# A change to a kernel

A Trainium2 kernel in Tile. Each change is traced through the code before it is run; then its result is given, and at the end why.

## The inputs

From the reference program:

~~~python
D_MODEL = 1024
BATCH = 1
SEQ = 512
DEPTH = 2
DEC_BATCH = 8
DEC_SEQ = 16
PAST_LEN = 512
CHUNK = 64
Q_BLOCK = 128
EPS = 1e-6
NEG = -1e30
F_MIN = 1e-12
MLA_HEADS = 8
MLA_NOPE = 64
MLA_ROPE = 32
MLA_V = 64
MLA_Q_LORA = 384
MLA_KV_LORA = 256
ROPE_THETA = 10000.0
MLA_SCALE = (MLA_NOPE + MLA_ROPE) ** -0.5
HG_HEADS = 8
HG_DK = 64
HG_DV = 64
HG_BLOCK = 16
DF_HEADS = 8
DF_DH = 32
DF_DV = 2 * DF_DH
DF_SCALE = DF_DH ** -0.5
N_BRANCH = 3
BR_WIDTH = 512
D_FF = 2816
CONV_W = 3
IN_SIZES = (MLA_Q_LORA, MLA_KV_LORA, MLA_ROPE,
            HG_HEADS * HG_DK, HG_HEADS * HG_DK, HG_HEADS * HG_DV, HG_HEADS * HG_DV,
            DF_HEADS * 2 * DF_DH, DF_HEADS * 2 * DF_DH, DF_HEADS * DF_DV,
            N_BRANCH * D_MODEL)
IN_COLS = sum(IN_SIZES)
kernel_name = 'hybrid_stream_mla_hgrn2_diffattn'
~~~

The reference program's inputs, by name, type and shape:

~~~text
x_prompt: float32 [1, 512, 1024]
x_sample: float32 [8, 16, 1024]
cache_mla_ckv: float32 [2, 8, 512, 256]
cache_mla_krope: float32 [2, 8, 512, 32]
cache_diff_k: float32 [2, 8, 512, 8, 64]
cache_diff_v: float32 [2, 8, 512, 8, 64]
state_hgrn: float32 [2, 8, 8, 64, 64]
state_ffn_conv: float32 [2, 8, 2, 2816]
norm_mix_g: float32 [2, 1024]
w_in: float32 [2, 1024, 7328]
mla_q_norm_g: float32 [2, 384]
mla_w_uq: float32 [2, 384, 768]
mla_kv_norm_g: float32 [2, 256]
mla_w_ukv: float32 [2, 256, 1024]
hgrn_lb_logits: float32 [2, 512]
hgrn_norm_g: float32 [2, 64]
diff_lambda: float32 [2, 4, 32]
diff_norm_g: float32 [2, 64]
w_branch: float32 [2, 3, 512, 1024]
w_out: float32 [2, 1024, 1024]
norm_ffn_g: float32 [2, 1024]
ffn_w_up: float32 [2, 1024, 5632]
ffn_conv_w: float32 [2, 3, 2816]
ffn_conv_b: float32 [2, 2816]
ffn_w_down: float32 [2, 2816, 1024]
norm_final_g: float32 [1024]
~~~

## The kernel

This version passes the check below. Parts that the changes do not touch are left out, as marked.

~~~python
import math
from contextlib import ExitStack
import concourse.bass as bass
import concourse.tile as tile
from concourse import mybir
from concourse._compat import with_exitstack
F32 = mybir.dt.float32
F32R = mybir.dt.float32r
U8 = mybir.dt.uint8
AF = mybir.ActivationFunctionType
ALU = mybir.AluOpType
AX = mybir.AxisListType
# ... lines 13 to 16 left out
SEQ = 512
NB = 8
NS = 16
PAST = 512
# ... lines 21 to 26 stand in the diff
BIG = 2.0 ** 63
FF = 2816
NF = FF // 128
MLA_SCALE = 96 ** -0.5
DF_SCALE = 32 ** -0.5
C_QL, C_HQ, C_HF, C_HI, C_HG, C_DQ, C_DK, C_DV, C_G = 0, 672, 1184, 1696, 2208, 2720, 3232, 3744, 4256
LEVELS = (1, 2, 4, 8, 16, 32, 64)
@with_exitstack
def body(ctx: ExitStack, tc: tile.TileContext, i, o, depth=DEPTH):
    nc = tc.nc
    V, A, G, PE, SY = nc.vector, nc.scalar, nc.gpsimd, nc.tensor, nc.sync
    pool = ctx.enter_context(tc.tile_pool(name="sb", bufs=1))
# ... lines 39 to 48 stand in the diff
        return pool.tile(shape, dt, tag=tag, bufs=bufs or BUFS[tag], name=f"{tag}_{cnt[0]}")
    def P(tag, shape=(128, 512)):
        cnt[0] += 1
        return pp.tile(list(shape), F32, tag=tag, bufs=BUFS[tag], name=f"{tag}_{cnt[0]}")
    def C(name, shape, dt=F32, bufs=1):
        cnt[0] += 1
        return pool.tile(shape, dt, tag=name, bufs=bufs, name=f"{name}_{cnt[0]}")
    def S1(n=2):
        return T("st", [128, 16])
    ident = C("ident", [128, 128])
# ... lines 59 to 81 left out
    def copy(dst, src):
        flip[0] ^= 1
        if flip[0]:
            A.copy(dst, src)
        else:
            V.tensor_copy(dst, src)
# ... lines 88 to 114 left out
    def split(hi, lo, src):
        A.copy(hi, src)
        V.tensor_tensor(lo, src, hi.bitcast(F32), op=ALU.subtract)
    def wload(ap, k, n):
        raw = T("wr", [128, k, n])
        SY.dma_start(raw[:], ap)
        hi, lo = T("wh", [128, k, n], F32R), T("wl", [128, k, n], F32R)
        split(hi[:], lo[:], raw[:])
        return hi, lo
    def wload2(w, c0, n=256):
        w = w.rearrange("(k p) n -> p k n", p=128)
        return [wload(w[:, 4 * u:4 * u + 4, c0:c0 + n], 4, n) for u in range(2)]
    def mm3(out, pairs):
        n = len(pairs)
        for j, (a, b) in enumerate(pairs):
            PE.matmul(out, lhsT=a, rhs=b, start=(j == 0), stop=(j == n - 1))
# ... lines 131 to 133 left out
    def norm_T(xs, gsrc):
        xh = [T("xh", [128, 4, TOK], F32R) for _ in range(2)]
        xl = [T("xl", [128, 4, TOK], F32R) for _ in range(2)]
# ... lines 137 to 141 left out
        for t in range(NT):
# ... lines 143 to 148 left out
            for h in range(2):
# ... lines 150 to 154 left out
                pv = ps[:].rearrange("p (k n) -> p k n", k=4)
                hi = xh[h][:, :, t * 128:(t + 1) * 128]
                split(hi, xl[h][:, :, t * 128:(t + 1) * 128], pv)
        return xh, xl
    def projB(w, c0, xh, xl, evac, tag="mm"):
        for h in range(2):
            ps = P(tag)
            prs = []
            cs = slice(h * HT, (h + 1) * HT)
            for u in range(len(w)):
                hi, lo = w[u]
                for k in range(4):
                    a, b = hi[:, k, c0:c0 + 128], lo[:, k, c0:c0 + 128]
                    prs += [(a, xh[u][:, k, cs]), (a, xl[u][:, k, cs]), (b, xh[u][:, k, cs])]
            mm3(ps[:, :HT], prs)
            evac(h, ps[:, :HT])
    def projA(w, xh, xl, t, n, out):
        prs = []
        cs = slice(t * 128, (t + 1) * 128)
        for u in range(len(w)):
            hi, lo = w[u]
# ... lines 176 to 181 left out
    for l in range(depth):
        W_in = i["w_in"][l]
        lam_init = 0.8 - 0.6 * math.exp(-0.3 * l)
        def dst(pname, sname, t):
            if t < 4:
                return o[pname][l, 0].rearrange("t ... -> t (...)")[t * 128:(t + 1) * 128] if False else flat(o[pname][l, 0])[t * 128:(t + 1) * 128]
            a = o[sname][l]
            return flat2(a)
        def flat(a):
            return a if len(a.shape) == 2 else a.rearrange("t h d -> t (h d)")
# ... lines 192 to 198 stand in the diff
        xh, xl = norm_T(xs, i["norm_mix_g"][l])
        gqk = T("pd", [128, 640])
        SY.dma_start(gqk[:, 0:384], i["mla_q_norm_g"][l].partition_broadcast(128))
        SY.dma_start(gqk[:, 384:640], i["mla_kv_norm_g"][l].partition_broadcast(128))
        z = [T("mx", [128, 640]) for _ in range(NT)]
        krt = [C("krt", [128, 96], bufs=NT) for _ in range(NT)]
        for u, c0 in enumerate((0, 256, 416)):
            w = wload2(W_in, C_QL + c0)
            for t in range(NT):
                ps = P("mm")
                projA(w, xh, xl, t, 256, ps[:, :256])
                if u < 2:
                    copy(z[t][:, u * 256:(u + 1) * 256], ps[:, :256])
                else:
# ... lines 213 to 224 stand in the diff
            A.activation(junk[:, :384], z[t][:, 0:384], AF.Square, scale=384 ** -0.5, accum_out=st[:, 0:1])
            A.activation(junk[:, :256], z[t][:, 384:640], AF.Square, scale=256 ** -0.5, accum_out=st[:, 1:2])
            rstd(st[:, 2:4], st[:, 0:2], 1)
            if t < 4:
# ... lines 229 to 232 left out
            SY.dma_start(dst("p_ckv", "s_ckv", t), cv[:])
            if t < 4:
                ps = P("tp")
                for k in range(2):
# ... lines 237 to 243 stand in the diff
            V.tensor_tensor(kr[:, 64:96], rt[:, 0:32], rt[:, 32:64], op=ALU.add)
            G.memset(kr[:, 0:64], 0.0)
            SY.dma_start(dst("p_krope", "s_krope", t), kr[:, 64:96])
            ql = T("t", [128, 384])
            V.scalar_tensor_tensor(ql[:], z[t][:, 0:384], st[:, 2:3], gqk[:, 0:384], op0=ALU.mult, op1=ALU.mult)
            ps = P("tp")
            for k in range(3):
# ... lines 251 to 269 stand in the diff
                    qn = qns[:, hf * 256:(hf + 1) * 256].rearrange("p (h d) -> p h d", d=64)
                    qr = qt[:, :, 64:96]
                A.copy(qn, pq[:, :, 0:64])
                ra = T("a", [128, 4, 64])
                V.tensor_tensor(ra[:, :, 0:32], pq[:, :, 64:96], rope[:, 0, t][:, None, :].to_broadcast([128, 4, 32]), op=ALU.mult)
# ... lines 275 to 278 left out
                if t < 4:
                    for h in range(4):
                        PE.transpose(ps[:96, h * 128:(h + 1) * 128], qt[:, h], ident[:])
                    q = T("pd", [96, 4, 128])
                    A.activation(q[:], ps[:96].rearrange("p (h n) -> p h n", h=4), AF.Copy, scale=MLA_SCALE)
                    qT[t, hf] = q
                else:
# ... lines 286 to 293 stand in the diff
        for p in range(4):
            PE.transpose(ps[:, p * 128:(p + 1) * 128], qns[:, p * 128:(p + 1) * 128], ident[:])
        qn_s = T("t", [128, 4, 128])
        A.activation(qn_s[:], ps[:].rearrange("p (h n) -> p h n", h=4), AF.Copy, scale=MLA_SCALE)
        ps = P("tp")
        for k in range(2):
            PE.transpose(ps[:, k * 128:(k + 1) * 128], ckv4[:, k * 128:(k + 1) * 128], ident[:])
# ... lines 301 to 308 stand in the diff
            PE.transpose(ps[:96, t * 128:(t + 1) * 128], krt[t][:], ident[:])
        V.tensor_copy(krT[64:96], ps[64:96])
        w_ukv = i["mla_w_ukv"][l].rearrange("(k p) n -> p k n", p=128)
        KT = [T("mx", [96, 512]) for _ in range(8)]
        vtok = [T("pd", [128, 512]) for _ in range(4)]
        wuv = [T("pd", [128, 2, 4, 64]) for _ in range(2)]
        wuk = [T("a", [128, 2, 2, 128]) for _ in range(2)]
        for f in range(2):
# ... lines 317 to 321 left out
            hi, lo = T("wh", [128, 2, 2, 256], F32R), T("wl", [128, 2, 2, 256], F32R)
# ... lines 323 to 335 left out
            for t in range(4):
                ps = P("mm")
                cs = slice(t * 128, (t + 1) * 128)
                mm3(ps[:, :256], [pr for k in range(2) for pr in (
                    (ckh[:, k, cs], hi[:, 1, k]), (ckl[:, k, cs], hi[:, 1, k]),
                    (ckh[:, k, cs], lo[:, 1, k]))])
# ... lines 342 to 348 stand in the diff
                for p in range(4):
                    PE.matmul(ps[:, p * 128:(p + 1) * 128], lhsT=wuk[p // 2][hh * 64:(hh + 1) * 64, p % 2, k],
# ... lines 351 to 425 stand in the diff
            tp = P("tp")
            for kt in range(4):
                PE.transpose(tp[:, kt * 128:(kt + 1) * 128], e[:, kt * 128:(kt + 1) * 128], ident[:])
            copy(at[:, :512], tp[:])
# ... lines 430 to 432 left out
            ov = P("ov")
# ... lines 434 to 438 left out
            for k in range(2):
                copy(ola[:, k, :, b], ov[:, k * 128:(k + 1) * 128].rearrange("p (h n) -> p h n", h=8))
        ov = P("ov")
        for h in range(8):
            for k in range(2):
                PE.matmul(ov[:, h * 64:(h + 1) * 64], lhsT=ola[:, k, h], rhs=wuv[h // 4][:, k, h % 4],
# ... lines 445 to 452 stand in the diff
        V.tensor_tensor(dl[:, 0], dl[:, 0], dl[:, 1], op=ALU.mult)
        V.tensor_tensor(dl[:, 2], dl[:, 2], dl[:, 3], op=ALU.mult)
        V.tensor_reduce(lam[:, 0:1], dl[:, 0], axis=AX.X, op=ALU.add)
        V.tensor_reduce(lam[:, 1:2], dl[:, 2], axis=AX.X, op=ALU.add)
        A.activation(lam[:, 2:4], lam[:, 0:2], AF.Exp)
        V.tensor_tensor(lam[:, 4:5], lam[:, 3:4], lam[:, 2:3], op=ALU.subtract)
        V.tensor_scalar(lam[:, 5:6], lam[:, 4:5], -lam_init, None, op0=ALU.add)
        nlam = lam[:, 5:6]
        gd = C("gd", [128, 1])
        gh = C("gh", [128, 1])
        for hh in range(2):
            SY.dma_start(gd[hh * 64:(hh + 1) * 64], i["diff_norm_g"][l][:, None])
# ... lines 465 to 484 stand in the diff
            for t in range(NT):
                ps = P("mm")
                projA(w, xh, xl, t, 256, ps[:, :256])
# ... lines 488 to 528 stand in the diff
                        PE.transpose(tp[:, k * 128:(k + 1) * 128], e[0][:, k * 128:(k + 1) * 128], ident[:])
                    at = T("a", [128, 512])
                    A.copy(at[:, :nk], tp[:, :nk])
                    for k in range(q + 1):
                        PE.matmul(ov[:, q * 128 + hh * 64:q * 128 + (hh + 1) * 64], lhsT=at[:, k * 128:(k + 1) * 128],
                                  rhs=dv[k][:, blk * 128 + hh * 64:blk * 128 + (hh + 1) * 64], start=(k == 0), stop=(k == q))
            on = T("t", [128, 512])
            headnorm(on[:].rearrange("p (h d) -> p h d", d=64), ov[:], 8, S1())
# ... lines 537 to 553 stand in the diff
                b = bh * 4 + b4
                kc = [T("pd", [128, 512]) for _ in range(4)]
                vc = [T("pd", [128, 512]) for _ in range(4)]
                for kt in range(4):
# ... lines 558 to 590 stand in the diff
                for kt in range(4):
                    PE.transpose(tp[:, kt * 128:(kt + 1) * 128], e[0][:, kt * 128:(kt + 1) * 128], ident[:])
                copy(at[:, :512], tp[:])
                tp = P("tp")
                PE.transpose(tp[:, :128], e[0][:, 512:640], ident[:])
                copy(at[:, 512:640], tp[:, :128])
                for blk in range(4):
                    for kt in range(5):
                        vv = vc[kt] if kt < 4 else dv[4]
                        PE.matmul(ov[32 * blk:32 * blk + 32, b4 * 128:(b4 + 1) * 128],
                                  lhsT=at[:, kt * 128 + 32 * blk:kt * 128 + 32 * blk + 32],
                                  rhs=vv[:, blk * 128:(blk + 1) * 128], start=(kt == 0), stop=(kt == 4),
                                  tile_position=(0, 32 * blk))
# ... lines 604 to 612 left out
            V.tensor_tensor(on[:], ov[:].rearrange("p (b d) -> p b d", b=4), bc(st[:, 12:16], 128), op=ALU.mult)
            tp = P("tp")
            tv = tp[:].rearrange("p (k h b n) -> p k h b n", k=4, h=2, b=4)
            for b4 in range(4):
                PE.transpose(tv[:, :, :, b4, :], on[:, b4], ident[:])
# ... lines 618 to 629 stand in the diff
                wg = wload2(W_in, C_G + n * D + u * 256)
# ... lines 631 to 637 stand in the diff
                    if first:
                        mx[blk] = T("mx", [128, TOK])
                    def ev2(h, ps):
                        cs = slice(h * HT, (h + 1) * HT)
                        V.scalar_tensor_tensor(mx[blk][:, cs] if first else sg[:, cs], sg[:, cs], 1.0, ps, op0=ALU.add, op1=ALU.mult)
                    projB([w], c * 128, [ohh], [oll], ev2)
                    if not first:
                        G.tensor_tensor(mx[blk][:], mx[blk][:], sg[:], op=ALU.add)
        mix(0, True, False)
        hv_, hg_ = [T("pd", [128, 512]) for _ in range(NT)], [T("pd", [128, 512]) for _ in range(NT)]
        for u in range(2):
            w = wload2(W_in, C_HI + u * 256)
            for t in range(NT):
                ps = P("mm")
                projA(w, xh, xl, t, 256, ps[:, :256])
                copy(hv_[t][:, u * 256:(u + 1) * 256], ps[:, :256])
        for u in range(2):
            w = wload2(W_in, C_HG + u * 256)
            for t in range(NT):
                ps = P("mm")
                projA(w, xh, xl, t, 256, ps[:, :256])
# ... lines 659 to 665 stand in the diff
            for c in range(2):
                q = T("pd", [128, TOK])
                qs.append(q)
                def evq(h, ps):
                    s = q[:, h * HT:(h + 1) * HT]
# ... lines 671 to 674 left out
            for c in range(2):
                p = 2 * u + c
                q = qs[c]
                k, Pt, X = T("pd", [128, TOK]), T("pd", [128, TOK]), T("pd", [128, TOK])
# ... lines 679 to 698 left out
                at = [T("a", [128, NT, 128]) for _ in range(2)]
# ... lines 700 to 702 left out
                for li, H in enumerate(LEVELS):
# ... lines 704 to 706 left out
                    E = T("e", [128, TOK])
                    ev4, pv, xv, qv, kv4 = v4(E), v4(Pt), v4(X), v4(q), v4(k)
                    A.activation(ev4[:, :, 1], pv[:, :, 1], AF.Exp)
                    V.tensor_tensor(ev4[:, :, 1], ev4[:, :, 1], qv[:, :, 1], op=ALU.mult)
                    if H == 1:
                        G.tensor_copy(ev4[:, :, 0], kv4[:, :, 0])
                    else:
# ... lines 714 to 730 stand in the diff
                A.activation(X[:], X[:], AF.Exp)
                V.tensor_tensor(q[:], q[:], Pt[:], op=ALU.mult)
                V.tensor_tensor(k[:], k[:], X[:], op=ALU.mult)
                kt_ = T("e", [128, NT, 128])
# ... lines 735 to 741 left out
                ov = P("ov")
                S = None
                for t in range(4):
                    if t:
                        PE.matmul(ov[:, t * 128:(t + 1) * 128], lhsT=q[:, t * 128:(t + 1) * 128], rhs=S[:], start=True, stop=False)
                    for hh in range(2):
                        hs = slice(hh * 64, (hh + 1) * 64)
# ... lines 749 to 751 left out
                    sp = P("tp")
                    PE.matmul(sp[:, :128], lhsT=kt_[:, t], rhs=hv_[t][:, p * 128:(p + 1) * 128], start=True, stop=True)
                    Sn = Sbd[t % 2]
                    for hh in range(2):
                        hs = slice(hh * 64, (hh + 1) * 64)
# ... lines 757 to 764 left out
                def fin(ovp, cols, n):
# ... lines 766 to 768 left out
                    tp = P("tp")
                    for t in range(n):
                        tt = t if n == 4 else 4
# ... lines 772 to 783 stand in the diff
                        PE.matmul(ip[hs, b * NS:(b + 1) * NS], lhsT=S0[hs, b], rhs=q[hs, 512 + b * NS:528 + b * NS],
                                  start=True, stop=True)
                isb = T("t", [128, 128])
                copy(isb[:], ip[:, :128])
                ov = P("ov")
                for hh in range(2):
                    hs = slice(hh * 64, (hh + 1) * 64)
                    PE.matmul(ov[:, hs], lhsT=at[hh][:, 4], rhs=hv_[4][:, p * 128 + hh * 64:p * 128 + (hh + 1) * 64],
# ... lines 792 to 798 stand in the diff
                    G.tensor_tensor(vb[:], hv_[4][:, p * 128 + hh * 64:p * 128 + (hh + 1) * 64][:, None, :].to_broadcast([128, NB, 64]),
                                    bc(bsel[:], 64), op=ALU.mult)
                    PE.matmul(sp[hs], lhsT=kt_[:, 4, hs], rhs=vb[:].rearrange("p b d -> p (b d)"), start=True, stop=True)
                tot = Pt[:, 512:640].rearrange("p (b n) -> p b n", n=NS)[:, :, NS - 1]
                V.tensor_tensor(S0[:], S0[:], bc(tot, 64), op=ALU.mult)
# ... lines 804 to 810 stand in the diff
        ml = [T("xl", [128, 4, TOK], F32R) for _ in range(2)]
        for blk in range(8):
# ... lines 813 to 819 stand in the diff
                SY.dma_start(x2[h][:, 4], i["x_sample"][:, :, h * 512:(h + 1) * 512].rearrange("b t d -> (b t) d"))
            else:
                SY.dma_start(x2[h][:], xpark[h])
        for u in range(4):
            w = wload2(i["w_out"][l], u * 256)
# ... lines 825 to 829 left out
        xh, xl = norm_T(x2, i["norm_ffn_g"][l])
        cw = T("pd", [128, NF, 20])
        for g in range(6):
            n = min(512, FF - g * 512)
            row = T("t", [20, 512])
            cs = slice(g * 512, g * 512 + n)
# ... lines 836 to 846 left out
        for u in range(NF // 2):
# ... lines 848 to 873 left out
            wv = wload2(up, FF + u * 256)
            for c in range(2):
# ... lines 876 to 880 left out
                def evv(h, ps):
                    if h == 0:
                        V.scalar_tensor_tensor(md[:, :HT], cc[:, 2:2 + HT], 0.5, ps, op0=ALU.mult, op1=ALU.mult)
                    else:
# ... lines 885 to 891 stand in the diff
            for k in range(n):
                PE.transpose(tp[:18, k * 128:(k + 1) * 128], cvo[:, 4 * g + k], ident[:])
            row = T("t", [18, 512])
            copy(row[:, :n * 128], tp[:18, :n * 128])
            cs = slice(g * 512, g * 512 + n * 128)
            SY.dma_start(o["p_conv"][l, 0, :, cs], row[0:2, :n * 128])
# ... lines 898 to 905 stand in the diff
                for k in range(n):
                    split(hi[:, k], lo[:, k], mid[4 * g + k][:])
                for kp in range(n // 2):
                    wh, wl = wload(dn[:, 4 * g + 2 * kp:4 * g + 2 * kp + 2, s * 512:(s + 1) * 512], 2, 512)
                    for t in range(NT):
                        cs = slice(t * 128, (t + 1) * 128)
# ... lines 912 to 920 left out
        xs = x2
# ... lines 922 to 930 left out
    for t in range(NT):
        st = S1()
# ... lines 933 to 937 left out
        for h in range(2):
            V.scalar_tensor_tensor(xs[h][:, t], xs[h][:, t], st[:, 3:4], gb[h][:], op0=ALU.mult, op1=ALU.mult)
            hs = slice(h * 512, (h + 1) * 512)
# ... lines 941 to 965 left out
    for li, H in enumerate(LEVELS):
        tp = np.arange(64)
        t = (tp // H) * 2 * H + H + tp % H
        masks[:, li] = (t[None, :] // (2 * H) == s[:, None] // (2 * H)) & ((s[:, None] // H) % 2 == 0)
    hh = (s // 16) % 2
# ... lines 971 to 992 left out
~~~

## The check

Each version is built for the chip and then run in the instruction-level simulator with its race detector on. The run must end, and the outputs must be finite and agree with the reference within bounds. A version can fail by a data race, a semaphore race, a deadlock, NaN or inf, wrong values, a read of memory that it has not written, or a refusal by the build. The simulator fills memory that was never written with NaN and refuses most reads of bytes that still belong to an earlier tile. Tile gives a tile its slot at its first write; tiles of one tag take their slots in the order in which the code first writes them, while other ready work may be reordered; a deadlock over slots is found when the kernel is built.

## Change 1, to the kernel above

~~~diff
--- before.py
+++ after.py
@@ -21,6 +21,7 @@
 TOK = SEQ + NB * NS
 NT = TOK // 128
 HT = TOK // 2
+TUNE = {}
 EPS = 1e-6
 F_MIN = 1e-12
 NEG = -1e30
@@ -39,10 +40,11 @@
     pp = ctx.enter_context(tc.tile_pool(name="ps", bufs=1, space=PSUM))
     dp = ctx.enter_context(tc.tile_pool(name="dr", bufs=1, space=DRAM))
     BUFS = {
-        "wr": 2, "wh": 3, "wl": 3, "xh": 2, "xl": 2, "oh": 2, "ol": 2,
-        "mx": 8, "pd": 18, "e": 4, "a": 2, "t": 2, "st": 12,
-        "mm": 2, "sc": 2, "tp": 1, "ov": 1,
+        "wr": 2, "wh": 3, "wl": 3, "xh": 2, "xl": 2, "ob": 3,
+        "mx": 8, "pd": 16, "g": 2, "e": 5, "a": 3, "t": 2, "st": 12,
+        "mm": 2, "sc": 3, "tp": 2, "ov": 1,
     }
+    BUFS.update(TUNE)
     cnt = [0]
     def T(tag, shape, dt=F32, bufs=None):
         cnt[0] += 1
@@ -192,7 +194,7 @@
         def flat2(a):
             return a.rearrange("b t d -> (b t) d") if len(a.shape) == 3 else a.rearrange("b t h d -> (b t) (h d)")
         if l == 0:
-            xs = [T("oh", [128, NT, 512]) for _ in range(2)]
+            xs = [T("ob", [128, NT, 512]) for _ in range(2)]
             for h in range(2):
                 SY.dma_start(xs[h][:, 0:4], i["x_prompt"][0, :, h * 512:(h + 1) * 512].rearrange("(t p) d -> p t d", p=128))
                 SY.dma_start(xs[h][:, 4], i["x_sample"][:, :, h * 512:(h + 1) * 512].rearrange("b t d -> (b t) d"))
@@ -213,12 +215,14 @@
                     copy(z[t][:, 512:640], ps[:, 96:224])
                     V.tensor_copy(krt[t][:, 0:32], ps[:, 224:256])
         w_uq = i["mla_w_uq"][l].rearrange("(k p) n -> p k n", p=128)
-        uq = [wload(w_uq[:, :, c * 256:(c + 1) * 256], 3, 256) for c in range(3)]
+        uq = [wload(w_uq[:, :, c * 384:(c + 1) * 384], 3, 384) for c in range(2)]
         oT = {}
         qT = {}
-        qr_s = []
-        ckh = T("oh", [128, 2, 512], F32R)
-        ckl = T("ol", [128, 2, 512], F32R)
+        qab_t = T("ob", [128, 2560])
+        qab = qab_t[:, :2048].rearrange("p (k b h n) -> p k b h n", k=2, b=NB, h=8)
+        qr_s = [qab_t[32 * bq:32 * bq + 32, 2048:].rearrange("p (b h n) -> p b h n", b=4, h=8) for bq in range(2)]
+        ckh = T("ob", [128, 2, 512], F32R)
+        ckl = T("ob", [128, 2, 512], F32R)
         for t in range(NT):
             st = S1()
             junk = T("t", [128, 512])
@@ -237,7 +241,7 @@
                     PE.transpose(ps[:, k * 128:(k + 1) * 128], cv[:, k * 128:(k + 1) * 128], ident[:])
                 split(ckh[:, :, t * 128:(t + 1) * 128], ckl[:, :, t * 128:(t + 1) * 128], ps[:, :256].rearrange("p (k n) -> p k n", k=2))
             kr = krt[t]
-            rt = S2 = C("krs", [128, 64], bufs=2)
+            rt = S2 = C("krs", [128, 64])
             V.tensor_tensor(rt[:, 0:32], kr[:, 0:32], rope[:, 0, t], op=ALU.mult)
             V.tensor_tensor(rt[:, 32:48], kr[:, 16:32], rope[:, 1, t, 0:16], op=ALU.mult)
             V.tensor_tensor(rt[:, 48:64], kr[:, 0:16], rope[:, 1, t, 16:32], op=ALU.mult)
@@ -251,19 +255,17 @@
                 PE.transpose(ps[:, k * 128:(k + 1) * 128], ql[:, k * 128:(k + 1) * 128], ident[:])
             qlh, qll = T("e", [128, 3, 128], F32R), T("e", [128, 3, 128], F32R)
             split(qlh[:], qll[:], ps[:, :384].rearrange("p (k n) -> p k n", k=3))
-            uqp = P("sc", (128, 2, 512))
-            for c in range(3):
+            uqp = [P("mm") for _ in range(2)]
+            for c in range(2):
                 hi, lo = uq[c]
-                dstp = uqp[:, 0, c * 256:(c + 1) * 256] if c < 2 else uqp[:, 1, 0:256]
-                mm3(dstp, [pr for k in range(3) for pr in (
+                mm3(uqp[c][:, :384], [pr for k in range(3) for pr in (
                     (qlh[:, k], hi[:, k]), (qll[:, k], hi[:, k]), (qlh[:, k], lo[:, k]))])
-            uqf = uqp[:].rearrange("p a n -> p (a n)")[:, :768].rearrange("p (h d) -> p h d", d=96)
             if t == 4:
                 qns = T("t", [128, 512])
             for hf in range(2):
                 qb = T("e", [128, 4, 96])
                 qt = qb[:]
-                pq = uqf[:, 4 * hf:4 * hf + 4]
+                pq = uqp[hf][:, :384].rearrange("p (h d) -> p h d", d=96)
                 if t < 4:
                     qn, qr = qt[:, :, 0:64], qt[:, :, 64:96]
                 else:
@@ -286,8 +288,6 @@
                     for h in range(4):
                         PE.transpose(ps[:32, h * 128:(h + 1) * 128], qr[:, h], ident[:])
                     for bq in range(2):
-                        if hf == 0:
-                            qr_s.append(T("pd", [32, 4, 8, NS]))
                         A.activation(qr_s[bq][:, :, 4 * hf:4 * hf + 4].rearrange("p b h n -> p h b n"),
                                      ps[:32].rearrange("p (h b n) -> p h b n", h=4, b=NB)[:, :, 4 * bq:4 * bq + 4], AF.Copy, scale=MLA_SCALE)
         ps = P("tp")
@@ -301,8 +301,9 @@
         PE.transpose(ps[:32, 256:384], krt[4][:, 64:96], ident[:])
         ckn = C("ckn", [128, 2, 128])
         copy(ckn[:], ps[:, :256].rearrange("p (k n) -> p k n", k=2))
-        krn = C("krn", [32, 128])
-        copy(krn[:], ps[:32, 256:384])
+        krn = C("krn", [64, 128])
+        copy(krn[0:32], ps[:32, 256:384])
+        copy(krn[32:64], ps[:32, 256:384])
         krT = T("pd", [96, 512])
         ps = P("tp")
         for t in range(4):
@@ -342,7 +343,6 @@
                 copy(vtok[t][:, f * 256:(f + 1) * 256], ps[:, :256])
         for h in range(8):
             SY.dma_start(KT[h][64:96], krT[64:96])
-        qab = T("oh", [128, 2, NB, 8, NS])
         for k in range(2):
             for hh in range(2):
                 ps = P("mm")
@@ -351,75 +351,78 @@
                               rhs=qn_s[hh * 64:(hh + 1) * 64, p], start=True, stop=True)
                 copy(qab[:, k].rearrange("p b (h two) n -> p h two b n", two=2)[:, :, hh],
                      ps[:].rearrange("p (h b n) -> p h b n", h=4, b=NB))
-        oah, oal = T("oh", [128, 4, TOK], F32R), T("ol", [128, 4, TOK], F32R)
-        def put_T(dh, dl, cols, tok):
+        oa = T("ob", [128, 4, TOK])
+        def put_T(dst_, cols, tok):
             ps = P("tp")
             for k in range(4):
                 PE.transpose(ps[:, k * 128:(k + 1) * 128], tok[:, k * 128:(k + 1) * 128], ident[:])
-            split(dh[:, :, cols], dl[:, :, cols], ps[:].rearrange("p (k n) -> p k n", k=4))
+            copy(dst_[:, :, cols], ps[:].rearrange("p (k n) -> p k n", k=4))
         for q in range(4):
             nk = (q + 1) * 128
             ov = P("ov")
             rs = S1()
-            for pr in range(4):
-                sc = P("sc", (128, 2, 512))
-                for j in range(2):
-                    h = 2 * pr + j
-                    PE.matmul(sc[:, j, :nk], lhsT=qT[q, h // 4][:, h % 4], rhs=KT[h][:, :nk], start=True, stop=True)
-                V.memset(sc[0:64, :, nk - 64:nk], NEG)
+            for h in range(8):
+                sc = P("sc")
+                PE.matmul(sc[:, :nk], lhsT=qT[q, h // 4][:, h % 4], rhs=KT[h][:, :nk], start=True, stop=True)
+                V.memset(sc[0:64, nk - 64:nk], NEG)
                 st = S1()
-                V.tensor_reduce(st[:, 0:2], sc[:, :, :nk], axis=AX.X, op=ALU.max, negate=True)
-                for j in range(2):
-                    h = 2 * pr + j
-                    e = T("e", [128, 512])
-                    A.activation(e[:, :nk], sc[:, j, :nk], AF.Exp, bias=st[:, j:j + 1], accum_out=rs[:, h:h + 1])
-                    tp = P("tp")
-                    for k in range(q + 1):
-                        PE.transpose(tp[:, k * 128:(k + 1) * 128], e[:, k * 128:(k + 1) * 128], ident[:])
-                    at = T("a", [128, 512])
-                    copy(at[:, :nk], tp[:, :nk])
-                    for k in range(q + 1):
-                        PE.matmul(ov[:, h * 64:(h + 1) * 64], lhsT=at[:, k * 128:(k + 1) * 128],
-                                  rhs=vtok[k][:, h * 64:(h + 1) * 64], start=(k == 0), stop=(k == q))
+                V.tensor_reduce(st[:, 0:1], sc[:, :nk], axis=AX.X, op=ALU.max, negate=True)
+                e = T("e", [128, 512])
+                A.activation(e[:, :nk], sc[:, :nk], AF.Exp, bias=st[:, 0:1], accum_out=rs[:, h:h + 1])
+                tp = P("tp")
+                for k in range(q + 1):
+                    PE.transpose(tp[:, k * 128:(k + 1) * 128], e[:, k * 128:(k + 1) * 128], ident[:])
+                at = T("a", [128, 512])
+                copy(at[:, :nk], tp[:, :nk])
+                for k in range(q + 1):
+                    PE.matmul(ov[:, h * 64:(h + 1) * 64], lhsT=at[:, k * 128:(k + 1) * 128],
+                              rhs=vtok[k][:, h * 64:(h + 1) * 64], start=(k == 0), stop=(k == q))
             V.reciprocal(rs[:, 8:16], rs[:, 0:8])
             ot = T("t", [128, 512])
             V.tensor_tensor(ot[:].rearrange("p (h d) -> p h d", h=8), ov[:].rearrange("p (h d) -> p h d", h=8),
                             bc(rs[:, 8:16], 64), op=ALU.mult)
-            put_T(oah, oal, slice(q * 128, (q + 1) * 128), ot)
-        ola = T("ol", [128, 2, 8, NB, NS])
+            put_T(oa, slice(q * 128, (q + 1) * 128), ot)
+        ola = T("ob", [128, 2, 8, NB, NS])
+        ps = P("tp")
         for b in range(NB):
+            for k in range(2):
+                PE.matmul(ps[:, b * NS:(b + 1) * NS], lhsT=qab[:, k, b], rhs=ckn[:, k, b * NS:(b + 1) * NS], start=(k == 0), stop=False)
+            p0 = 32 * (b // 4)
+            PE.matmul(ps[:, b * NS:(b + 1) * NS], lhsT=qr_s[b // 4][:, b % 4], rhs=krn[p0:p0 + 32, b * NS:(b + 1) * NS], start=False, stop=True)
+        snew = C("snew", [128, NB, NS])
+        V.tensor_copy(snew[:], ps[:, :128].rearrange("p (b n) -> p b n", b=NB))
+        smx = C("smx", [128, NB])
+        V.tensor_reduce(smx[:], snew[:], axis=AX.X, op=ALU.max)
+        for b in range(NB):
+            p0 = 32 * (b // 4)
             kv = [T("pd", [128, 2, 256]) for _ in range(2)]
             kr = C("krc", [128, 4, 32], bufs=2)
             for u in range(2):
                 SY.dma_start(kv[u][:], i["cache_mla_ckv"][l, b, u * 256:(u + 1) * 256].rearrange("(k p) d -> p k d", p=128))
             SY.dma_start(kr[:], i["cache_mla_krope"][l, b].rearrange("(k p) d -> p k d", p=128))
-            cT = [T("pd", [128, 528]) for _ in range(2)]
+            cT = [T("pd", [128, 512]) for _ in range(2)]
             for k in range(2):
                 ps = P("tp")
                 for kt in range(4):
                     PE.transpose(ps[:, kt * 128:(kt + 1) * 128], kv[kt // 2][:, kt % 2, k * 128:(k + 1) * 128], ident[:])
-                copy(cT[k][:, :512], ps[:])
-                G.tensor_copy(cT[k][:, 512:528], ckn[:, k, b * NS:(b + 1) * NS])
-            rT = T("pd", [32, 528])
+                copy(cT[k][:], ps[:])
+            rT = T("t", [64, 512])
             ps = P("tp")
             for kt in range(4):
                 PE.transpose(ps[:32, kt * 128:(kt + 1) * 128], kr[:, kt], ident[:])
-            copy(rT[:, :512], ps[:32])
-            G.tensor_copy(rT[:, 512:528], krn[:, b * NS:(b + 1) * NS])
-            sc = P("sc", (128, 2, 512))
-            for hv in range(2):
-                cs = slice(hv * 264, (hv + 1) * 264)
-                for k in range(2):
-                    PE.matmul(sc[:, hv, :264], lhsT=qab[:, k, b], rhs=cT[k][:, cs], start=(k == 0), stop=False)
-                PE.matmul(sc[:, hv, :264], lhsT=qr_s[b // 4][:, b % 4], rhs=rT[:, cs], start=False, stop=True)
+            copy(rT[p0:p0 + 32], ps[:32])
+            sc = P("sc")
+            for k in range(2):
+                PE.matmul(sc[:], lhsT=qab[:, k, b], rhs=cT[k][:], start=(k == 0), stop=False)
+            PE.matmul(sc[:], lhsT=qr_s[b // 4][:, b % 4], rhs=rT[p0:p0 + 32], start=False, stop=True)
             st = S1()
-            V.tensor_reduce(st[:, 0:1], sc[:, :, :264], axis=AX.XY, op=ALU.max, negate=True)
+            V.tensor_reduce(st[:, 6:7], sc[:], axis=AX.X, op=ALU.max)
+            V.tensor_scalar(st[:, 0:1], st[:, 6:7], smx[:, b:b + 1], -1.0, op0=ALU.max, op1=ALU.mult)
             e = T("e", [128, 640])
             G.memset(e[:, 512:640], 0.0)
-            A.activation(e[:, 0:264], sc[:, 0, :264], AF.Exp, bias=st[:, 0:1], accum_out=st[:, 1:2])
-            A.activation(e[:, 264:512], sc[:, 1, :248], AF.Exp, bias=st[:, 0:1], accum_out=st[:, 2:3])
-            A.activation(e[:, 512 + b * NS:528 + b * NS], sc[:, 1, 248:264], AF.Exp, bias=st[:, 0:1], accum_out=st[:, 3:4])
-            V.tensor_reduce(st[:, 4:5], st[:, 1:4], axis=AX.X, op=ALU.add)
+            A.activation(e[:, 0:512], sc[:], AF.Exp, bias=st[:, 0:1], accum_out=st[:, 1:2])
+            A.activation(e[:, 512 + b * NS:528 + b * NS], snew[:, b], AF.Exp, bias=st[:, 0:1], accum_out=st[:, 2:3])
+            V.tensor_tensor(st[:, 4:5], st[:, 1:2], st[:, 2:3], op=ALU.add)
             V.reciprocal(st[:, 5:6], st[:, 4:5])
             V.tensor_scalar(e[:], e[:], st[:, 5:6], None, op0=ALU.mult)
             at = T("a", [128, 640])
@@ -445,8 +448,8 @@
                           start=(k == 0), stop=(k == 1))
         ot = T("t", [128, 512])
         copy(ot[:], ov[:])
-        put_T(oah, oal, slice(512, 640), ot)
-        oT[0] = (oah, oal)
+        put_T(oa, slice(512, 640), ot)
+        oT[0] = oa
         lam = C("lam", [128, 8])
         dl = C("dl", [128, 4, 32])
         SY.dma_start(dl[:], i["diff_lambda"][l].partition_broadcast(128))
@@ -465,20 +468,6 @@
             SY.dma_start(gh[hh * 64:(hh + 1) * 64], i["hgrn_norm_g"][l][:, None])
         V.tensor_scalar(gh[:], gh[:], 0.5, None, op0=ALU.mult)
         V.tensor_scalar(gd[:], gd[:], 1.0 - lam_init, None, op0=ALU.mult)
-        dqT = [T("pd", [128, TOK]) for _ in range(4)]
-        dkT = [T("pd", [128, TOK]) for _ in range(4)]
-        for u in range(2):
-            w = wload2(W_in, C_DQ + u * 256)
-            for c in range(2):
-                def ev(h, ps, blk=2 * u + c):
-                    A.activation(dqT[blk][:, h * HT:(h + 1) * HT], ps, AF.Copy, scale=DF_SCALE)
-                projB(w, c * 128, xh, xl, ev)
-        for u in range(2):
-            w = wload2(W_in, C_DK + u * 256)
-            for c in range(2):
-                def ev(h, ps, blk=2 * u + c):
-                    copy(dkT[blk][:, h * HT:(h + 1) * HT], ps)
-                projB(w, c * 128, xh, xl, ev)
         dv = [T("pd", [128, 512]) for _ in range(NT)]
         for u in range(2):
             w = wload2(W_in, C_DV + u * 256)
@@ -488,41 +477,67 @@
                 copy(dv[t][:, u * 256:(u + 1) * 256], ps[:, :256])
         for t in range(NT):
             SY.dma_start(dst("p_dv", "s_dv", t), dv[t][:])
-            ps = P("tp")
-            for blk in range(4):
-                PE.transpose(ps[:, blk * 128:(blk + 1) * 128], dkT[blk][:, t * 128:(t + 1) * 128], ident[:])
-            kt_ = T("t", [128, 512])
-            copy(kt_[:], ps[:])
-            SY.dma_start(dst("p_dk", "s_dk", t), kt_[:])
-        och, ocl = T("oh", [128, 4, TOK], F32R), T("ol", [128, 4, TOK], F32R)
+        dqT, dkT = [None] * 4, [None] * 4
+        dkn = T("pd", [128, 4, 128])
+        Qz = [T("pd", [128, 2, NB, 2, NS]) for _ in range(4)]
+        def c_inproj(u):
+            w = wload2(W_in, C_DQ + u * 256)
+            for c in range(2):
+                blk = 2 * u + c
+                dqT[blk] = T("pd", [128, TOK])
+                def ev(h, ps):
+                    A.activation(dqT[blk][:, h * HT:(h + 1) * HT], ps, AF.Copy, scale=DF_SCALE)
+                projB(w, c * 128, xh, xl, ev)
+            w = wload2(W_in, C_DK + u * 256)
+            for c in range(2):
+                blk = 2 * u + c
+                dkT[blk] = T("pd", [128, TOK])
+                def ev(h, ps):
+                    copy(dkT[blk][:, h * HT:(h + 1) * HT], ps)
+                projB(w, c * 128, xh, xl, ev)
+            for blk in (2 * u, 2 * u + 1):
+                G.memset(Qz[blk][:].rearrange("p j b h n -> p (j b h n)"), 0.0)
+                for hh in range(2):
+                    for j in range(2):
+                        p0 = hh * 64 + j * 32
+                        G.tensor_copy(Qz[blk][p0:p0 + 32, j, :, hh], dqT[blk][p0:p0 + 32, 512:640].rearrange("p (b n) -> p b n", b=NB))
+                G.tensor_copy(dkn[:, blk], dkT[blk][:, 512:640])
+        def c_kout(u):
+            for t in range(NT):
+                ps = P("tp")
+                for c in range(2):
+                    PE.transpose(ps[:, c * 128:(c + 1) * 128], dkT[2 * u + c][:, t * 128:(t + 1) * 128], ident[:])
+                kt_ = T("t", [128, 256])
+                copy(kt_[:], ps[:, :256])
+                SY.dma_start(dst("p_dk", "s_dk", t)[:, u * 256:(u + 1) * 256], kt_[:])
+        oc = T("ob", [128, 4, TOK])
         def headnorm(on, ps, n, st):
             sq = T("t", [128, 512])
             A.activation(sq[:, :n * 64], ps, AF.Square)
             V.tensor_reduce(st[:, 0:n], sq[:, :n * 64].rearrange("p (h d) -> p h d", d=64), axis=AX.X, op=ALU.add)
             rstd(st[:, 0:n], st[:, 0:n], 64)
             V.tensor_tensor(on, ps.rearrange("p (h d) -> p h d", d=64), bc(st[:, 0:n], 64), op=ALU.mult)
-        def split_g(hi, lo, ps, g):
-            A.activation(hi, ps, AF.Copy, scale=g)
-            V.scalar_tensor_tensor(lo, ps, g, hi.bitcast(F32), op0=ALU.mult, op1=ALU.subtract)
+        def copy_g(dst_, ps, g):
+            A.activation(dst_, ps, AF.Copy, scale=g)
         for blk in range(4):
+            if blk % 2 == 0:
+                c_inproj(blk // 2)
             ov = P("ov")
             for q in range(4):
                 nk = (q + 1) * 128
                 for hh in range(2):
-                    sc = P("sc", (128, 2, 512))
-                    for j in range(2):
-                        p0 = hh * 64 + j * 32
-                        PE.matmul(sc[:, j, :nk], lhsT=dqT[blk][p0:p0 + 32, q * 128:(q + 1) * 128],
-                                  rhs=dkT[blk][p0:p0 + 32, :nk], start=True, stop=True)
-                    V.memset(sc[0:64, :, nk - 64:nk], NEG)
                     st = S1()
-                    V.tensor_reduce(st[:, 0:2], sc[:, :, :nk], axis=AX.X, op=ALU.max, negate=True)
                     e = [T("e", [128, 512]) for _ in range(2)]
                     for j in range(2):
-                        A.activation(e[j][:, :nk], sc[:, j, :nk], AF.Exp, bias=st[:, j:j + 1], accum_out=st[:, 2 + j:3 + j])
+                        sc = P("sc")
+                        p0 = hh * 64 + j * 32
+                        PE.matmul(sc[:, :nk], lhsT=dqT[blk][p0:p0 + 32, q * 128:(q + 1) * 128],
+                                  rhs=dkT[blk][p0:p0 + 32, :nk], start=True, stop=True)
+                        V.memset(sc[0:64, nk - 64:nk], NEG)
+                        V.tensor_reduce(st[:, j:j + 1], sc[:, :nk], axis=AX.X, op=ALU.max, negate=True)
+                        A.activation(e[j][:, :nk], sc[:, :nk], AF.Exp, bias=st[:, j:j + 1], accum_out=st[:, 2 + j:3 + j])
                     V.reciprocal(st[:, 4:6], st[:, 2:4])
-                    V.tensor_tensor(st[:, 6:7], st[:, 5:6], nlam, op=ALU.mult)
-                    V.tensor_scalar(e[1][:, :nk], e[1][:, :nk], st[:, 6:7], None, op0=ALU.mult)
+                    V.tensor_scalar(e[1][:, :nk], e[1][:, :nk], st[:, 5:6], nlam, op0=ALU.mult, op1=ALU.mult)
                     V.scalar_tensor_tensor(e[0][:, :nk], e[0][:, :nk], st[:, 4:5], e[1][:, :nk], op0=ALU.mult, op1=ALU.add)
                     tp = P("tp")
                     for k in range(q + 1):
@@ -537,17 +552,20 @@
             ps = P("tp")
             for q in range(4):
                 PE.transpose(ps[:, q * 128:(q + 1) * 128], on[:, q * 128:(q + 1) * 128], ident[:])
-            split_g(och[:, blk, 0:512], ocl[:, blk, 0:512], ps[:], gd[:])
-        dkn = T("pd", [128, 4, 128])
-        for blk in range(4):
-            G.tensor_copy(dkn[:, blk], dkT[blk][:, 512:640])
-        Qz = [T("pd", [128, 2, NB, 2, NS]) for _ in range(4)]
-        for blk in range(4):
-            G.memset(Qz[blk][:].rearrange("p j b h n -> p (j b h n)"), 0.0)
-            for hh in range(2):
-                for j in range(2):
-                    p0 = hh * 64 + j * 32
-                    V.tensor_copy(Qz[blk][p0:p0 + 32, j, :, hh], dqT[blk][p0:p0 + 32, 512:640].rearrange("p (b n) -> p b n", b=NB))
+            copy_g(oc[:, blk, 0:512], ps[:], gd[:])
+            if blk % 2:
+                c_kout(blk // 2)
+        ps = P("tp")
+        pv = ps[:, :256].rearrange("p (b j n) -> p b j n", b=NB, j=2)
+        for b in range(NB):
+            for j in range(2):
+                for blk in range(4):
+                    PE.matmul(pv[32 * blk:32 * blk + 32, b, j], lhsT=Qz[blk][:, j, b], rhs=dkn[:, blk, b * NS:(b + 1) * NS],
+                              start=True, stop=True, tile_position=(0, 32 * blk))
+        snew = C("snew", [128, NB, 2, NS])
+        V.tensor_copy(snew[:], pv)
+        smx = C("smx", [128, NB, 2])
+        V.tensor_reduce(smx[:], snew[:], axis=AX.X, op=ALU.max)
         for bh in range(2):
             ov = P("ov")
             for b4 in range(4):
@@ -558,33 +576,27 @@
                     SY.dma_start(kc[kt][:], i["cache_diff_k"][l, b, kt * 128:(kt + 1) * 128].rearrange("t h d -> t (h d)"))
                 for kt in range(4):
                     SY.dma_start(vc[kt][:], i["cache_diff_v"][l, b, kt * 128:(kt + 1) * 128].rearrange("t h d -> t (h d)"))
-                sc = [P("sc", (128, 2, 512)) for _ in range(2)]
+                sc = [P("sc") for _ in range(2)]
                 for blk in range(4):
                     tp = P("tp")
                     for kt in range(4):
                         PE.transpose(tp[:, kt * 128:(kt + 1) * 128], kc[kt][:, blk * 128:(blk + 1) * 128], ident[:])
-                    kT = T("a", [128, 528])
-                    copy(kT[:, :512], tp[:])
-                    G.tensor_copy(kT[:, 512:528], dkn[:, blk, b * NS:(b + 1) * NS])
+                    kT = T("a", [128, 512])
+                    copy(kT[:], tp[:])
                     for j in range(2):
-                        for hv in range(2):
-                            PE.matmul(sc[j][32 * blk:32 * blk + 32, hv, :264], lhsT=Qz[blk][:, j, b],
-                                      rhs=kT[:, hv * 264:(hv + 1) * 264], start=True, stop=True,
-                                      tile_position=(0, 32 * blk))
+                        PE.matmul(sc[j][32 * blk:32 * blk + 32], lhsT=Qz[blk][:, j, b], rhs=kT[:], start=True, stop=True,
+                                  tile_position=(0, 32 * blk))
                 st = S1()
                 e = [T("e", [128, 640]) for _ in range(2)]
                 for j in range(2):
-                    V.tensor_reduce(st[:, j:j + 1], sc[j][:, :, :264], axis=AX.XY, op=ALU.max, negate=True)
                     G.memset(e[j][:, 512:640], 0.0)
-                    A.activation(e[j][:, 0:264], sc[j][:, 0, :264], AF.Exp, bias=st[:, j:j + 1], accum_out=st[:, 2 + j:3 + j])
-                    A.activation(e[j][:, 264:512], sc[j][:, 1, :248], AF.Exp, bias=st[:, j:j + 1], accum_out=st[:, 4 + j:5 + j])
-                    A.activation(e[j][:, 512 + b * NS:528 + b * NS], sc[j][:, 1, 248:264], AF.Exp, bias=st[:, j:j + 1],
-                                 accum_out=st[:, 6 + j:7 + j])
+                    V.tensor_reduce(st[:, 6 + j:7 + j], sc[j][:], axis=AX.X, op=ALU.max)
+                    V.tensor_scalar(st[:, j:j + 1], st[:, 6 + j:7 + j], smx[:, b, j:j + 1], -1.0, op0=ALU.max, op1=ALU.mult)
+                    A.activation(e[j][:, 0:512], sc[j][:], AF.Exp, bias=st[:, j:j + 1], accum_out=st[:, 2 + j:3 + j])
+                    A.activation(e[j][:, 512 + b * NS:528 + b * NS], snew[:, b, j], AF.Exp, bias=st[:, j:j + 1], accum_out=st[:, 4 + j:5 + j])
                 V.tensor_tensor(st[:, 8:10], st[:, 2:4], st[:, 4:6], op=ALU.add)
-                V.tensor_tensor(st[:, 8:10], st[:, 8:10], st[:, 6:8], op=ALU.add)
                 V.reciprocal(st[:, 10:12], st[:, 8:10])
-                V.tensor_tensor(st[:, 12:13], st[:, 11:12], nlam, op=ALU.mult)
-                V.tensor_scalar(e[1][:], e[1][:], st[:, 12:13], None, op0=ALU.mult)
+                V.tensor_scalar(e[1][:], e[1][:], st[:, 11:12], nlam, op0=ALU.mult, op1=ALU.mult)
                 V.scalar_tensor_tensor(e[0][:], e[0][:], st[:, 10:11], e[1][:], op0=ALU.mult, op1=ALU.add)
                 at = T("a", [128, 640])
                 tp = P("tp")
@@ -618,12 +630,13 @@
             cs = slice(512 + bh * 64, 512 + (bh + 1) * 64)
             for hh in range(2):
                 hs = slice(hh * 64, (hh + 1) * 64)
-                split_g(och[hs, :, cs], ocl[hs, :, cs],
-                        tp[hs].rearrange("p (k h n) -> p k h n", k=4, h=2)[:, :, hh], gd[hs])
-        oT[2] = (och, ocl)
+                copy_g(oc[hs, :, cs], tp[hs].rearrange("p (k h n) -> p k h n", k=4, h=2)[:, :, hh], gd[hs])
+        oT[2] = oc
         mx = {}
         def mix(n, first, last):
-            ohh, oll = oT[n]
+            ohh, oll = T("ob", [128, 4, TOK], F32R), T("ob", [128, 4, TOK], F32R)
+            for k in range(4):
+                split(ohh[:, k], oll[:, k], oT[n][:, k])
             wb = i["w_branch"][l, n].rearrange("(k p) n -> p k n", p=128)
             res = []
             for u in range(4):
@@ -631,7 +644,7 @@
                 w = wload(wb[:, :, u * 256:(u + 1) * 256], 4, 256)
                 for c in range(2):
                     blk = 2 * u + c
-                    sg = T("e", [128, TOK])
+                    sg = T("g", [128, TOK])
                     def ev(h, ps):
                         A.activation(sg[:, h * HT:(h + 1) * HT], ps, AF.Tanh, scale=0.5)
                     projB(wg, c * 128, xh, xl, ev)
@@ -659,7 +672,7 @@
                 s = hg_[t][:, u * 256:(u + 1) * 256]
                 A.activation(s, ps[:, :256], AF.Tanh, scale=0.5)
                 V.scalar_tensor_tensor(s, s, 1.0, ps[:, :256], op0=ALU.add, op1=ALU.mult)
-        obh, obl = T("oh", [128, 4, TOK], F32R), T("ol", [128, 4, TOK], F32R)
+        ob = T("ob", [128, 4, TOK])
         for u in range(2):
             wq = wload2(W_in, C_HQ + u * 256)
             qs = []
@@ -714,17 +727,17 @@
                         A.activation(ev4[:, :, 0], xv[:, :, 0], AF.Exp)
                         V.tensor_tensor(ev4[:, :, 0], ev4[:, :, 0], kv4[:, :, 0], op=ALU.mult)
                     nt = n // 128
-                    ps = P("sc", (128, 2, 512))
+                    ps = [P("sc") for _ in range(2)]
                     for t in range(nt):
                         tv = E[:, t * 128:(t + 1) * 128].rearrange("p (n two h) -> p n two h", two=2, h=H)
                         for hh in range(2):
                             hs = slice(hh * 64, (hh + 1) * 64)
-                            PE.matmul(ps[:, hh, t * 64:(t + 1) * 64], lhsT=E[hs, t * 128:(t + 1) * 128],
+                            PE.matmul(ps[hh][:, t * 64:(t + 1) * 64], lhsT=E[hs, t * 128:(t + 1) * 128],
                                       rhs=tv[hs, :, 1], start=True, stop=True)
                     for hh in range(2):
                         dstv = at[hh][:, :nt].rearrange("p a (n two h) -> p a n two h", two=2, h=H)[:, :, :, 1]
                         mk = masks[:, li].rearrange("p (n h) -> p n h", h=H)[:, None].to_broadcast([128, nt, 64 // H, H])
-                        V.copy_predicated(dstv, mk, ps[:, hh, :nt * 64].rearrange("p (a n h) -> p a n h", a=nt, h=H))
+                        V.copy_predicated(dstv, mk, ps[hh][:, :nt * 64].rearrange("p (a n h) -> p a n h", a=nt, h=H))
                     V.tensor_tensor(xv[:, :, 0], xv[:, :, 0], bc(pv[:, :, 1, H - 1], H), op=ALU.add)
                     V.tensor_tensor(pv[:, :, 1], pv[:, :, 1], bc(pv[:, :, 0, H - 1], H), op=ALU.add)
                 A.activation(Pt[:], Pt[:], AF.Exp)
@@ -772,12 +785,12 @@
                         V.tensor_tensor(on[:, t * 128:(t + 1) * 128], on[:, t * 128:(t + 1) * 128],
                                         hg_[tt][:, p * 128:(p + 1) * 128], op=ALU.mult)
                         PE.transpose(tp[:, t * 128:(t + 1) * 128], on[:, t * 128:(t + 1) * 128], ident[:])
-                    split_g(obh[:, p, cols], obl[:, p, cols], tp[:, :n * 128], gh[:])
+                    copy_g(ob[:, p, cols], tp[:, :n * 128], gh[:])
                 fin(ov[:], slice(0, 512), 4)
                 S0 = T("e", [128, NB, 64])
                 for hh in range(2):
                     SY.dma_start(S0[hh * 64:(hh + 1) * 64], i["state_hgrn"][l, :, 2 * p + hh].rearrange("b k v -> k b v"))
-                ip = P("mm")
+                ip = P("sc")
                 for b in range(NB):
                     for hh in range(2):
                         hs = slice(hh * 64, (hh + 1) * 64)
@@ -792,7 +805,7 @@
                               start=True, stop=False)
                     PE.matmul(ov[:, hs], lhsT=isb[:], rhs=ident[:, hs], start=False, stop=True)
                 fin(ov[:, :128], slice(512, 640), 1)
-                sp = P("mm")
+                sp = P("sc")
                 for hh in range(2):
                     hs = slice(hh * 64, (hh + 1) * 64)
                     vb = T("t", [128, NB, 64])
@@ -804,7 +817,7 @@
                 V.tensor_tensor(S0[:], S0[:], sp[:].rearrange("p (b d) -> p b d", b=NB), op=ALU.add)
                 for hh in range(2):
                     SY.dma_start(o["s_hgrn"][l, :, 2 * p + hh].rearrange("b k v -> k b v"), S0[hh * 64:(hh + 1) * 64])
-        oT[1] = (obh, obl)
+        oT[1] = ob
         mix(2, False, False)
         mix(1, False, True)
         mh = [T("xh", [128, 4, TOK], F32R) for _ in range(2)]
@@ -813,7 +826,7 @@
             hi = mh[blk // 4][:, blk % 4]
             A.activation(hi, mx[blk][:], AF.Copy, scale=0.5)
             V.scalar_tensor_tensor(ml[blk // 4][:, blk % 4], mx[blk][:], 0.5, hi.bitcast(F32), op0=ALU.mult, op1=ALU.subtract)
-        x2 = [T("oh", [128, NT, 512]) for _ in range(2)]
+        x2 = [T("ob", [128, NT, 512]) for _ in range(2)]
         for h in range(2):
             if l == 0:
                 SY.dma_start(x2[h][:, 0:4], i["x_prompt"][0, :, h * 512:(h + 1) * 512].rearrange("(t p) d -> p t d", p=128))
@@ -885,7 +898,7 @@
                         V.scalar_tensor_tensor(md[:, HT:SEQ], cc[:, 2 + HT:2 + SEQ], 0.5, ps[:, :SEQ - HT], op0=ALU.mult, op1=ALU.mult)
                         V.scalar_tensor_tensor(md[:, SEQ:].rearrange("p (b n) -> p b n", n=NS), csv[:, :, 2:18], 0.5,
                                                ps[:, SEQ - HT:].rearrange("p (b n) -> p b n", n=NS), op0=ALU.mult, op1=ALU.mult)
-                projB(wv, c * 128, xh, xl, evv)
+                projB(wv, c * 128, xh, xl, evv, 'sc')
         for g in range(6):
             n = min(4, NF - 4 * g)
             tp = P("tp")
@@ -898,8 +911,7 @@
             SY.dma_start(o["s_conv"][l, :, :, cs].rearrange("b j f -> (b j) f"), row[2:18, :n * 128])
         dn = i["ffn_w_down"][l].rearrange("(k p) n -> p k n", p=128)
         for s in range(2):
-            s2 = [P("sc", (128, 2, 512)) for _ in range(2)]
-            acc = [s2[0][:, 0], s2[0][:, 1], s2[1][:, 0], s2[1][:, 1], P("mm")[:]]
+            acc = [P(tg)[:] for tg in ("mm", "mm", "sc", "sc", "sc")]
             for g in range(6):
                 n = min(4, NF - 4 * g)
                 hi, lo = T("xh", [128, 4, TOK], F32R), T("xl", [128, 4, TOK], F32R)
~~~

### Trace

1. Hunks in order.
 - `TUNE = {}`, `BUFS.update(TUNE)`; tags `oh`/`ol` (2+2) become `ob` (3); `pd` 18→16, new `g` 2, `e` 5, `a` 3, `sc` 3, `tp` 2.
 - `xs` moves to `ob`. `uq` becomes two loads of [128,3,384]. `qab` and `qr_s` become views of `qab_t`; `ckh`, `ckl` move to `ob`. `krs` goes to one buffer.
 - `uqp` becomes two `mm` banks; `krn` becomes [64,128] with two copies.
 - `oa` replaces the `oah`/`oal` pair; MLA scores use one-bank `sc`; new `snew` and `smx`; `ola` in `ob`.
 - Differential branch: `c_inproj`, `c_kout`, `oc` in `ob`, `copy_g`, a new `snew` block, one-bank `sc`.
 - `mix` now makes `ohh`, `oll` in `ob` and splits `oT[n]`; `sg` in `g`.
 - HGRN: `ob` tile, two `sc` per level, `ip`/`sp` in `sc`.
 - `x2` in `ob`; `evv` in `sc`; `acc` from two `mm` and three `sc`.

2. PSUM. The old `sc` took two 2 KiB banks per slot: mm 2 + sc 4 + tp 1 + ov 1 = 8. Now mm 2 + sc 3 + tp 2 + ov 1 = 8. The Trainium skill's PSUM page gives 8 banks, so this fits. `acc` takes five tiles, two `mm` and three `sc`, exactly the slots of those tags.

3. SBUF per partition. Large `ob` tiles are 4*640*4 = 10240 bytes, and `qab_t` is 2560*4 = 10240. Old `oh`+`ol` was 40960, new `ob` 30720: −10240. `pd` at 2560 a slot: −5120. `e` +2632, `a` +2632, `g` +5120. A `wload` slot goes from 4096 to 3*384*4 = 4608, over 8 slots +4096. `snew` 1024, `smx` 64, `krs` −256. The sum is about −48 before padding, so the change does not visibly grow space.

4. MLA operands. `qr_s[1]` sits on partitions 32 to 63 and meets `krn[32:64]` or `rT[32:64]`; both operands of that matmul start at 32. Only `rT[p0:p0 + 32]` is written, and only that range is read. `krn[32:64]` is filled by `copy(krn[32:64], ps[:32, 256:384])` before the `snew` matmuls. Both halves of `qr_s` are filled for `hf` 0 and 1 at t = 4.

5. The MLA `snew` bank holds eight groups in turn at 16-column offsets. Each opens with `start=(k == 0)` and ends with the `krn` matmul before the next opens. The skill's PSUM page says a first matmul clears bits over the bank but not data, so finished groups keep their values. In the differential block each group is one matmul on quadrant `32 * blk`, with nothing to accumulate. As to accumulation, that closes.

6. New scalar operands. `tensor_scalar(e[1], st[:, 5:6], nlam, ...)` has two [128,1] F32 scalars; the Vector page asks only that the two share a dtype. `smx[:, b:b + 1]` is written by the reduce before the loop. Both are legal, and `-1.0` in the max step follows as op1, giving −max.

7. `pd` at 16. In MLA: `gqk` 1, `q` 8, `krT` 1, `vtok` 4, `wuv` 2 = 16 among the printed allocations. In the differential branch: `dv` 5, `dkn` 1, `Qz` 4, one pair each of `dqT` and `dkT` = 14. For u = 1, the u = 0 pairs have had their last readers, since `c_kout(0)` stands before `c_inproj(1)`. In the sample loop: `dv[4]`, four `Qz`, four `kc`, four `vc` = 13. These fit; HGRN's lines 679 to 698 are left out, so its total is not formed.

8. `ob`, slots 0 to 2, by order of first write at l = 0. `xs[0]`, `xs[1]` take two. Their last printed read before the reload into `x2` is `norm_T`, and both are then free. `ckh`, `ckl` are first written at t = 0 and `qab_t` at t = 4: three live. `ckh`/`ckl` are last read in the `vtok` products of the f loop. `oa` is first written by `put_T` at q = 0, after those reads, and takes one of their slots. `ola` is first written in the sample loop and takes the other. Live now: `qab_t`, `oa`, `ola`, exactly three.

9. Next, `oc`. `qab_t` has its last reader at b = 7 and `ola` in the `ov` product after it. `oc` is first written by `copy_g(oc[:, blk, 0:512], ...)` at blk 0, so it gets a released slot. `oT[0] = oa` and `oT[2] = oc` keep both tiles needed: `oa` by `mix(0)`, `oc` by `mix(2, False, False)` after HGRN. Going into `mix(0, True, False)`: two slots held, one free.

10. Inside `mix(0)`: `ohh, oll = T("ob", ...), T("ob", ...)`, then `for k in range(4): split(ohh[:, k], oll[:, k], oT[n][:, k])`. `split` is `A.copy(hi, src)` and then `V.tensor_tensor(lo, src, hi.bitcast(F32), ...)`.
 - k = 0, ScalarE: first write of `ohh`; it takes the third slot. Held: `oa`, `oc`, `ohh`.
 - k = 0, VectorE: first write of `oll`; it needs a fourth slot.
 - k = 1 to 3: ScalarE can go on, but every VectorE split writes `oll` and reads `oa`.

11. Can any holder be released first? `oa` goes free only after all its readers, and the blocked subtraction at k = 0 is itself one of them: `src` is `oT[0][:, 0]`. The k = 3 subtraction, its last reader, also writes `oll`. `ohh` goes free only after `projB([w], c * 128, [ohh], [oll], ev2)`, which also reads `oll`. `oc` goes free only after `mix(2)`, whose split allocates two `ob` tiles behind `oll` in the same tag. So all three releases lie behind the first write of `oll`, and reordering other ready work cannot help.

12. Could the count be higher than 3? `T` uses `bufs or BUFS[tag]`, the `ob` calls pass no `bufs`, and `BUFS.update(TUNE)` adds nothing since `TUNE = {}`. No printed line fills `TUNE`. In the earlier code `oah`, `oal`, `och`, `ocl` filled four slots and `mix` read them directly, allocating nothing. The change halves what is kept but adds a split pair while its source is still live: 1 + 1 + 2 = 4 against 3.

13. Later places. `mix(2)` would hold `oc`, the HGRN tile `ob`, `ohh` and `oll`, again four against three. `mix(1)` would hold `ob`, `ohh`, `oll`, which is three. `x2` follows after these release. The two `sc` tiles per level, and `ip`/`sp`, fit in three.

14. Weighing. Steps 2 to 7 find no fault in what they look at. Step 11 gives a wait cycle over `ob` slots that holds on every schedule and is met in layer 0 at `mix(0)`; such a cycle is found when the kernel is built, before any value exists. The forecast is a deadlock at the first write of `oll`.

Verdict before the run: it deadlocks (chance of passing: 4 in 100).

### Result

The version deadlocked.

~~~text
DeadlockException: Deadlock detected!
Tile gh_2746_16395 (needed by I-16397, InstDMACopy from kernel.py::468) is waiting for a slot of tag 'gh' of pool 'sb' (bufs=1); all of that tag's slots are held by gh_570_2412.
Tile krc_2646_15977 (needed by I-15980, InstDMACopy from kernel.py::402) is waiting for a slot of tag 'krc' of pool 'sb' (bufs=2); all of that tag's slots are held by krc_2614_15849, krc_2630_15913.
Tile ob_1122_5017 (needed by I-5019, InstTensorTensor from kernel.py::119) is waiting for a slot of tag 'ob' of pool 'sb' (bufs=3); all of that tag's slots are held by ob_1121_5016, ob_255_1309, ob_603_2718.
Tile wh_1145_5210 (needed by I-5212, InstTensorCopy from kernel.py::118) is waiting for a slot of tag 'wh' of pool 'sb' (bufs=3); all of that tag's slots are held by wh_1124_5028, wh_1127_5034, wh_1130_5040.
Tile wr_1150_5220 (needed by I-5221, InstDMACopy from kernel.py::122) is waiting for a slot of tag 'wr' of pool 'sb' (bufs=2); all of that tag's slots are held by wr_1144_5208, wr_1147_5214.
Tile mm_1139_5127 (needed by I-5128, InstMatmult from kernel.py::132) is waiting for a slot of tag 'mm' of pool 'ps' (bufs=2); all of that tag's slots are held by mm_1136_5098, mm_1137_5112.
If the tiles on a line above must be live at the same time, raise bufs= for their tag or give some of them another tag.
  line 1002, in kernel: nc = build(arrays)
  line 994, in build: with tile.TileContext(nc) as tc:
~~~

## Why change 1 failed

Another version passed the same check. Against the failing version (the hunks that bear on the fault; one other is left out):

~~~diff
--- before.py
+++ after.py
@@ -352,6 +352,11 @@
                 copy(qab[:, k].rearrange("p b (h two) n -> p h two b n", two=2)[:, :, hh],
                      ps[:].rearrange("p (h b n) -> p h b n", h=4, b=NB))
         oa = T("ob", [128, 4, TOK])
+        def split_o(src):
+            hi, lo = T("ob", [128, 4, TOK], F32R), T("ob", [128, 4, TOK], F32R)
+            for k in range(4):
+                split(hi[:, k], lo[:, k], src[:, k])
+            return hi, lo
         def put_T(dst_, cols, tok):
             ps = P("tp")
             for k in range(4):
@@ -449,7 +456,7 @@
         ot = T("t", [128, 512])
         copy(ot[:], ov[:])
         put_T(oa, slice(512, 640), ot)
-        oT[0] = oa
+        oT[0] = split_o(oa)
         lam = C("lam", [128, 8])
         dl = C("dl", [128, 4, 32])
         SY.dma_start(dl[:], i["diff_lambda"][l].partition_broadcast(128))
@@ -631,12 +638,9 @@
             for hh in range(2):
                 hs = slice(hh * 64, (hh + 1) * 64)
                 copy_g(oc[hs, :, cs], tp[hs].rearrange("p (k h n) -> p k h n", k=4, h=2)[:, :, hh], gd[hs])
-        oT[2] = oc
         mx = {}
         def mix(n, first, last):
-            ohh, oll = T("ob", [128, 4, TOK], F32R), T("ob", [128, 4, TOK], F32R)
-            for k in range(4):
-                split(ohh[:, k], oll[:, k], oT[n][:, k])
+            ohh, oll = oT[n]
             wb = i["w_branch"][l, n].rearrange("(k p) n -> p k n", p=128)
             res = []
             for u in range(4):
@@ -657,6 +661,7 @@
                     if not first:
                         G.tensor_tensor(mx[blk][:], mx[blk][:], sg[:], op=ALU.add)
         mix(0, True, False)
+        oT[2] = split_o(oc)
         hv_, hg_ = [T("pd", [128, 512]) for _ in range(NT)], [T("pd", [128, 512]) for _ in range(NT)]
         for u in range(2):
             w = wload2(W_in, C_HI + u * 256)
@@ -817,8 +822,8 @@
                 V.tensor_tensor(S0[:], S0[:], sp[:].rearrange("p (b d) -> p b d", b=NB), op=ALU.add)
                 for hh in range(2):
                     SY.dma_start(o["s_hgrn"][l, :, 2 * p + hh].rearrange("b k v -> k b v"), S0[hh * 64:(hh + 1) * 64])
-        oT[1] = ob
         mix(2, False, False)
+        oT[1] = split_o(ob)
         mix(1, False, True)
         mh = [T("xh", [128, 4, TOK], F32R) for _ in range(2)]
         ml = [T("xl", [128, 4, TOK], F32R) for _ in range(2)]
~~~

The message names a full tag: `ob` has bufs=3, and ob_1122_5017, needed by I-5019 (InstTensorTensor), waits while ob_1121_5016, ob_255_1309 and ob_603_2718 hold every slot. The first number in a name counts allocations in code order: 33 after gh_570 comes `oc` as 603, `oa` is the earlier 255, and 1121 and 1122 are the consecutive pair `ohh`, `oll`. So these are `oll`, `ohh`, `oa` and `oc`, met in `mix(0, True, False)` of layer 0.

There `ohh, oll = T("ob", ...), T("ob", ...)` is followed by `split(ohh[:, k], oll[:, k], oT[n][:, k])`. `A.copy(hi, src)` takes the third slot for `ohh`. The subtraction's first write of `lo` needs a fourth. That subtraction is itself a reader of `oa`, `ohh` is read beside `oll` by the subtraction and by `projB`, and `oc` waits for `mix(2)`. No holder can be released: 1 + 1 + 2 = 4 against 3. That a tile takes its slot at first write comes from the check's text; that a slot returns only after all of its tile's accessors is how Tile releases a tile. The waits on `gh`, `krc`, `wh`, `wr` and `mm` are likely consequences.

The repair cures it. `oT[0] = split_o(oa)` runs once `qab_t` and `ola` are done, so three tiles are live; `oa` then frees a slot for `oc`. `oT[2] = split_o(oc)` follows `mix(0)`, `oT[1] = split_o(ob)` follows `mix(2)`, and `ohh, oll = oT[n]` allocates nothing.

On a chip. The build stops while the instructions are being ordered, so no program exists and nothing reaches a chip.

The trace in hindsight. The forecast was right. Steps 10 and 11 decided it: the fourth `ob` tile is first written by the very subtraction that must run before `oa` can be released. The message bears this out with the same tag, three holders and an InstTensorTensor as the blocked instruction. 

Step 13's second fault, four tiles in `mix(2)`, is absent from the passing version: `oc` is split before `ob` is first written, and `ob` only after `mix(2)`. In the failing version it was not run.

The result settles the doubt in step 12: the message prints bufs=3. Step 7 leaves HGRN's `pd` total open because lines are left out.

To carry over. When a change keeps one unsplit tile in place of a high and low pair and splits it later into tiles of the same tag, count the source, both outputs and every other tile still held at the first write of the second output, and compare that with the tag's bufs.
